# A change to a kernel

A Trainium2 kernel in raw Bass. Each change is traced through the code before it is run; then its result is given, and at the end why.

## The inputs

From the reference program:

~~~python
D_MODEL = 1024
BATCH = 1
SEQ = 256
DEPTH = 2
HEAD_DIM = 64
N_Q_A = 16
N_KV_A = 2
GROUP_A = N_Q_A // N_KV_A
WINDOW = 128
BLOCK = 128
N_H_B = 16
ROT_DIM = HEAD_DIM // 4
ROPE_THETA = 500000.0
D_FF = -(-8 * D_MODEL // (3 * 256)) * 256
N_MIXERS = 2
N_A = (DEPTH + 1) // 2
N_B = DEPTH // 2
QKV_A = (N_Q_A + 2 * N_KV_A) * HEAD_DIM
QKV_B = 3 * N_H_B * HEAD_DIM
EPS = 1e-6
DEPTH_2 = 1
D_MIX = D_MODEL
D_A = D_MIX // 2
D_B = D_MIX - D_A
N_HEADS_A = 8
HEAD_DIM_A = D_A // N_HEADS_A
N_GROUPS_B = 8
GROUP_DIM_B = D_B // N_GROUPS_B
CHUNK = 128
CONV_WIDTH = 31
D_IN = 2 * D_A + 2 * D_B
D_FF_2 = -(-8 * D_MODEL // (3 * 256)) * 256
N_MOD = 6
_drawn_inputs = setup_inputs
def setup_inputs(seed=0):
    out = dict(first_inputs(seed))
    for name, value in second_inputs(seed + 1).items():
        if name != "x":
            out[name + "_2"] = value
    return out
def setup_inputs(seed=0):
    import zlib
    import numpy as np
    out = dict(_drawn_inputs(seed))
    spreads = {}
    factors = {'ada_b': 3.793,
     'norm1_g': 4.121,
     'q_norm_a': 8.0,
     'k_norm_a': 8.0,
     'sinks_a': 6.178,
     'b_in_2': 6.057,
     'a_ln_g_2': 18.811,
     'a_ln_b_2': 43.473,
     'b_conv_b_2': 4.953,
     'b_gn_g_2': 7.866,
     'b_gn_b_2': 40.211,
     'out_norm_a_g_2': 3.547,
     'out_norm_b_g_2': 2.994,
     'a_spatial_b_2': 4.201,
     'norm2_g_2': 4.137,
     'ada_f_b_2': 2.717}
    for name, (base, spread) in spreads.items():
        noise = np.random.default_rng([zlib.crc32(name.encode()), seed]).standard_normal(out[name].shape)
        drawn = base * np.exp(spread * noise) if base else spread * noise
        out[name] = __import__('jax').numpy.asarray(drawn.astype(out[name].dtype))
    for name, factor in factors.items():
        out[name] = (out[name] * factor).astype(out[name].dtype)
    return out
~~~

## The kernel

This version passes the check below. Parts that the changes do not touch are left out, as marked.

~~~python
from contextlib import ExitStack
import numpy as np
import concourse.bass as bass
from concourse import mybir
F32 = mybir.dt.float32
F32R = mybir.dt.float32r
BF16 = mybir.dt.bfloat16
I32 = mybir.dt.int32
ALU = mybir.AluOpType
ACT = mybir.ActivationFunctionType
AX_X = mybir.AxisListType.X
P = 128
D = 1024
T = 256
KT = D // P
HD = 64
DFF = 2816
FT = DFF // P
# ... lines 19 to 25 stand in the diff
ROT = HD // 4
SCALE = HD ** -0.5
NEG = -1e30
UNITS = [("qkv_a", 5), ("wo_a", 4), ("gu0", 22), ("dn0", 11), ("qkv_b", 12), ("wo_b", 4), ("gu1", 22),
         ("dn1", 11), ("w_in", 8), ("w_out", 4), ("gu2", 22), ("dn2", 11)]
BANKS = [("qkv_a", 2), ("wo_a", 2), ("gu0", 11), ("dn0", 3), ("qkv_b", 6), ("wo_b", 2), ("gu1", 11),
         ("dn1", 3), ("w_in", 4), ("w_out", 2), ("gu2", 11), ("dn2", 3)]
def starts(counts):
    at, out = 0, {}
    for name, n in counts:
        out[name] = at
        at += n
    return out
# ... lines 39 to 49 stand in the diff
MODS_BY_OUT = [6, 18, 30]
MODS_BY_DOWN = [12, 24, 36]
QA_GROUPS = [[0], [1, 2, 3, 4], [5, 6, 7, 8]]
QA_ROWS = [8, 0, 1, 2, 3, 4, 5, 6, 7]
QA_PRODUCT = [0, 4, 5, 6, 7, 0, 1, 2, 3]
ROWS = [("ada_b", 96), ("ada_b_2", 48), ("ada_f_b", 16), ("norm2_g", 16), ("norm1_g_2", 8),
        ("norm2_g_2", 8), ("norm_f_g", 8), ("b_in_2", 16), ("b_conv_b_2", 4), ("b_gn_g_2", 4),
        ("b_gn_b_2", 4), ("out_norm_a_g_2", 4), ("out_norm_b_g_2", 4), ("gap", 20),
        ("norm1_g", 16), ("q_norm_a", 1), ("k_norm_a", 1), ("b_conv_w_2", 4 * CONV)]
COL = starts(ROWS)
N_ROWS = sum(n for _, n in ROWS)
# ... lines 61 to 81 left out
C_INVF, C_ROPE, C_KEEP, C_EPS, C_HALFPI, C_ONE = range(6)
# ... lines 83 to 90 left out
    for base in (0, HD):
# ... lines 92 to 101 left out
    for base in (0, HD):
# ... lines 103 to 125 left out
def build(nc, a, out):
    ctx = ExitStack()
    with ctx:
        def sb(name, shape, dt=F32, stack=ctx):
            return stack.enter_context(nc.sbuf_tensor(name, shape, dt))
        def ps(name, shape):
            return ctx.enter_context(nc.psum_tensor(name, shape, F32))
        def sem(name):
            return ctx.enter_context(nc.semaphore(name))
# ... lines 135 to 140 left out
        XH = sb("XH", [P, KT, T], F32R)
        XL = sb("XL", [P, KT, T], F32R)
        TMP = sb("TMP", [P, KT, T])
        CONST = sb("CONST", [P, K_W])
        VC = sb("VC", [P, N_ROWS])
        MOD = sb("MOD", [P, 160])
        COND = sb("COND", [P, 2 * KT])
        PART = sb("PART", [P, 16 * (40 - FOLDED)])
        COEF = sb("COEF", [P, KT])
        STD = sb("STD", [P, 2])
        RSTD = sb("RSTD", [P, 2])
# ... lines 152 to 158 left out
        with s1:
# ... lines 160 to 176 left out
            QRS = sb("QRS", [P, 3, 16], F32, s1)
# ... lines 178 to 181 left out
            SM = sb("SM", [P, 2, 6, 4], F32, s1)
# ... lines 183 to 194 left out
        s3 = ExitStack()
        with s3:
            Y0 = sb("Y0", [P, 4, CONV - 1 + T], F32, s3)
            CV = sb("CV", [P, 4, T], F32, s3)
            UG = sb("UG", [P, 4, T], F32, s3)
            VX = sb("VX", [P, 2, DA], F32, s3)
            WSP = sb("WSP", [P, 8, P], F32, s3)
            TRIL = sb("TRIL", [P, P], F32, s3)
            WT = sb("WT", [P, 8, P], F32, s3)
            BSB = sb("BSB", [P, 4, P], F32, s3)
            LNG = sb("LNG", [P, DA], F32, s3)
            LNB = sb("LNB", [P, DA], F32, s3)
            BV = sb("BV", [P, DA], F32, s3)
            SG = sb("SG", [P, 4, T], F32, s3)
            VN = sb("VN", [P, 2, DA], F32, s3)
# ... lines 210 to 215 stand in the diff
            UL = sb("UL", [P, KT, T + 2], F32R, s5)
        s4 = ExitStack()
        with s4:
            XO = sb("XO", [P, KT, T], F32, s4)
# ... lines 220 to 225 left out
        M = ps("M", [P, 8, T])
        AUX = ps("AUX", [P, 8, T])
        MB = M[:, :, :].rearrange("p (b h) t -> p b (h t)", h=2)
        AB4 = AUX[:, :, :].rearrange("p (b h) t -> p b (h t)", h=2)
# ... lines 230 to 237 stand in the diff
            return CONST[:, K0["cols"] + i:K0["cols"] + i + 1]
        def vc(name, i, n=1):
            return VC[:, COL[name] + i:COL[name] + i + n]
        def mod(layer, chunk, i, n=1):
            at = layer * 48 + chunk * 8 + i
            return MOD[:, at:at + n]
        IDENT, ROTM, BLK, ONES, TNEG, ONEG = (kc(n) for n in ("ident", "rot", "blk", "ones", "tneg", "oneg"))
        XTOK = TMP[:, :, :].rearrange("p (m a) t -> p m (a t)", m=2)
        landed = [sem(f"landed{i}") for i in range(4)]
        h_ready, l_ready, w_used, bank_done = sem("h_ready"), sem("l_ready"), sem("w_used"), sem("bank_done")
        a_landed = [sem(f"a_landed{i}") for i in range(2)]
        early_landed = [[sem(f"early_landed{i}_{h}") for h in range(2)] for i in range(len(EARLY))]
        a_chain, acc_red, mod_ready, acc_turned, part_ready = (sem(n) for n in ("a_chain", "acc_red", "mod_ready", "acc_turned", "part_ready"))
        x_ready, sq_ready, sq_sum, ssq_ready, std_ready = (sem(n) for n in ("x_ready", "sq_ready", "sq_sum", "ssq_ready", "std_ready"))
        rstd_ready, rstd_spread, coef_ready, t_ready = (sem(n) for n in ("rstd_ready", "rstd_spread", "coef_ready", "t_ready"))
        hh_ready, xin_ready = sem("hh_ready"), sem("xin_ready")
        uh_ready, ul_ready, rb_ready, bi_ready, first_scaled = (sem(n) for n in ("uh_ready", "ul_ready", "rb_ready", "bi_ready", "first_scaled"))
        silu_ready, midf_ready, midh_ready, mid_ready = (sem(n) for n in ("silu_ready", "midf_ready", "midh_ready", "mid_ready"))
        crows_in, const_in, early_rows_in, late_rows_in, x_in, pos_in, misc_in = (
            sem(n) for n in ("crows_in", "const_in", "early_rows_in", "late_rows_in", "x_in", "pos_in", "misc_in"))
        c_turned, cond_ready, rows_turned, vc_ready, x_turned = (sem(n) for n in ("c_turned", "cond_ready", "rows_turned", "vc_ready", "x_turned"))
        masks_ready, ang_v, ang_s, trig_ready, sink_ready, gain_ready = (
            sem(n) for n in ("masks_ready", "ang_v", "ang_s", "trig_ready", "sink_ready", "gain_ready"))
        qa_sq, qa_gain, qa_ssq, qa_std, qa_rs, qa_spread, qa_n, qa_rot, qa_c, qa_t2, qa_q, ks_t, ks_ready, v_turn, v_turned, va_ready = (
            sem(n) for n in ("qa_sq", "qa_gain", "qa_ssq", "qa_std", "qa_rs", "qa_spread", "qa_n", "qa_rot", "qa_c", "qa_t2", "qa_q", "ks_t", "ks_ready", "v_turn", "v_turned", "va_ready"))
        sa_s, sa_m, sa_mr, sa_nm, sa_d, sa_p, sa_e, sa_t, sa_r, sa_pn, sa_tr, sa_ptc, sa_o = (
            sem(n) for n in ("sa_s", "sa_m", "sa_mr", "sa_nm", "sa_d", "sa_p", "sa_e", "sa_t", "sa_r", "sa_pn", "sa_tr", "sa_ptc", "sa_o"))
        qb_ev, sb_z, sb_zp, sb_az, sb_ex, sb_ln, sb_sp, sb_e, sb_a, sb_o = (
# ... lines 266 to 274 stand in the diff
        def kp(w):
            return w.rearrange("(t p) n -> p t n", p=P)
        ada_src = [kp(a["ada_w"][0]), kp(a["ada_w"][1]), kp(a["ada_w_2"][0]), kp(a["ada_f_w"])]
        gate_src = [kp(a["w_gate"][0]), kp(a["w_gate"][1]), kp(a["w_ffn_in_2"][0])[:, :, 0:DFF]]
# ... lines 279 to 282 left out
        in_src, out_src = kp(a["w_in_2"][0]), kp(a["w_out_2"][0])
# ... lines 284 to 296 left out
        def load_rows(engine, tiles, loaded):
            for name, r, n, tile, at in row_pieces():
                if tile not in tiles:
                    continue
                src = a[name]
# ... lines 302 to 314 left out
        def _(sp):
# ... lines 316 to 327 left out
            def ada_block(b):
                ada_load(ada_src[b // 12], 512 * (b % 12), b)
# ... lines 330 to 334 left out
            def load_square(base, k, src, col, half=None):
                unit_free(base, k)
                s, t0 = slot(base, k), 4 * (k % 2 if half is None else half)
                for q in range(2):
                    sp.dma_start(RAW[:, s, 1024 * q:1024 * q + 1024].rearrange("p (t n) -> p t n", t=2),
                                 src[:, t0 + 2 * q:t0 + 2 * q + 2, col:col + 512]).then_inc(landed[s], 16)
            def load_gate_up(layer, base, k, col, i=0):
# ... lines 342 to 345 left out
                sp.dma_start(view[:, :, 256:512], up_src[layer][:, t0:t0 + 4, bass.ds(col, 256)]).then_inc(landed[s], 16)
            def load_down(layer, base, k, row, i=0):
# ... lines 348 to 350 left out
                for q in range(2):
                    sp.dma_start(RAW[:, s, 1024 * q:1024 * q + 1024].rearrange("p (t n) -> p t n", t=1),
                                 down_src[layer][:, bass.ds(rows[q], 1), :]).then_inc(landed[s], 16)
            def feed_forward(layer):
                base, (b0, steps) = U0[f"gu{layer}"], GU_BLOCKS[layer]
                def step(i, before, first):
                    b = b0 + before
                    for k in range(4):
                        load_gate_up(layer, base + 4 * before, k, i * 512 + (512 * before + 256 * (k // 2)), i)
# ... lines 360 to 369 stand in the diff
                for k in range(2):
                    load_down(layer, base, k, 2 * k)
                if 5 in steps:
                    ada_block(GU_BLOCKS[layer][0] + 5)
                with sp.Fori(0, 2) as i:
                    for k in range(2, 6):
                        load_down(layer, base, k, i * 8 + 2 * k, i)
                        if k % 2 == 1 and b0 is not None:
                            b = b0 + k // 4
# ... lines 379 to 401 left out
            for g in range(6):
                for k in range(2):
                    load_square(U0["qkv_b"], 2 * g + k, qkv_b_src, QKV_B_COLS[g])
                if g in (1, 4):
                    ada_block(QKV_B_BLOCKS[g // 3])
            for k in range(4):
                if k == 2:
                    ada_block(QKV_B_BLOCKS[2])
# ... lines 410 to 421 stand in the diff
                sp.dma_start(out[0, m * P:(m + 1) * P, :], OUT[:, m, :]).then_inc(o_stored, 16)
            sp.wait_ge(o_stored, 32)
        @block.gpsimd
        def _(pool):
# ... lines 426 to 430 left out
            def square_sum(n):
# ... lines 432 to 436 left out
                pool.tensor_tensor(SQS[:, :], TMP[:, 0, :], TMP[:, 1, :], ALU.add).then_inc(sq_sum, 1)
                for j in range(2, 4 if n in (0, 6) else KT):
                    pool.wait_ge(sq_ready, KT * n + j + 1)
                    pool.wait_ge(sq_sum, sums_added(n, j - 1))
                    pool.tensor_tensor(SQS[:, :], SQS[:, :], TMP[:, j, :], ALU.add).then_inc(sq_sum, 1)
# ... lines 442 to 444 left out
            pool.dma_start(WSP[:, :, :], a["a_spatial_w_2"][0].rearrange("h t s -> t h s")).then_inc(mx_in, 16)
            pool.dma_start(TRIL[:, :], a["tril"]).then_inc(mx_in, 16)
            for e in range(2):
                pool.dma_start(BSB[HD * e:HD * e + HD, :, :],
                               a["a_spatial_b_2"][0].rearrange("(j e) t -> e j t", e=2)[e].partition_broadcast(HD)).then_inc(mx_in, 16)
# ... lines 450 to 455 stand in the diff
        def _(act):
            act.dma_start(CONST[:, :], a["kept"]).then_inc(const_in, 16)
            act.dma_start(POSI[:, :], a["positions"][0].partition_broadcast(P)).then_inc(pos_in, 16)
            def high(base, k, i=0):
                s = slot(base, k)
                act.wait_ge(landed[s], landed_by(base, k, i))
                if base + k >= 4:
                    act.wait_ge(w_used, base + k - 3 + 4 * i)
                act.activation(WH[:, s, :], RAW[:, s, :], ACT.Copy).then_inc(h_ready, 1)
# ... lines 465 to 602 left out
            def sa_exp(b):
# ... lines 604 to 606 left out
                for e in range(2):
                    for blk, lo, hi in ((0, 0, P), (1, P, 3 * P)):
                        root = 4 * (b % 4) + 2 * blk + e
                        act.activation(PR[:, b % 2, e, lo:hi], MB[:, 2 - 2 * (b % 2) + e, lo:hi], ACT.Exp,
                                       scale=QRS[:, 1 + b // 4, root:root + 1],
                                       bias=SM[:, b % 2, 1, 2 * e + blk:2 * e + blk + 1],
# ... lines 613 to 615 left out
            def sa_divide(b):
                act.wait_ge(sa_r, b + 1)
                p = b % 2
                for e in range(2):
                    for blk, lo, hi in ((0, 0, P), (1, P, 3 * P)):
                        act.activation(PR[:, p, e, lo:hi], PR[:, p, e, lo:hi], ACT.Copy,
                                       scale=SM[:, p, 5, 2 * e + blk:2 * e + blk + 1]).then_inc(sa_pn, 1)
# ... lines 623 to 641 left out
            def qb_copy(g):
                if g % 3 < 2:
                    dst, at = (QB, KB)[g % 3], 4 * (g // 3)
                    for n in range(4):
# ... lines 646 to 651 left out
                        act.activation(dst[:, at + n, :], M[:, 4 * (g % 2) + n, :], ACT.Copy,
                                       scale=SCALE if g % 3 == 0 else 1.0).then_inc(qb_ev, 1)
# ... lines 654 to 702 left out
            sb_high(7)
            feed_forward(1)
            base = U0["w_in"]
            high(base, 0)
# ... lines 707 to 715 stand in the diff
                act.wait_ge(first_scaled, 13 + j)
                act.activation(SG[:, j, :], SG[:, j, :], ACT.Sigmoid, bias=BI[:, j:j + 1]).then_inc(mx_sg, 1)
            high(base, 5)
# ... lines 719 to 775 stand in the diff
                act.wait_ge(o_turned, q + 1)
                act.activation(OUT[:, q // 2, 512 * (q % 2):512 * (q % 2) + 512], MB[:, q, :], ACT.Copy).then_inc(o_copied, 1)
        @block.vector
        def _(dve):
            GAINS = [("norm1_g", 0), ("norm2_g", 0), ("norm1_g", 8), ("norm2_g", 8), ("norm1_g_2", 0),
                     ("norm2_g_2", 0), ("norm_f_g", 0)]
            def low(base, k, i=0):
                s = slot(base, k)
                dve.wait_ge(h_ready, base + k + 1 + 4 * i)
                dve.tensor_tensor(WL[:, s, :], RAW[:, s, :], WH[:, s, :], ALU.subtract).then_inc(l_ready, 1)
            def ada_sum(b, second, i=0, rows=range(KT)):
                for kt in rows:
                    w = EARLY[b if b < len(EARLY) else 0][:, kt, :]
                    scale = COND[:, KT * second + kt:KT * second + kt + 1]
                    if b < len(EARLY):
                        if kt % 4 == 0:
                            dve.wait_ge(early_landed[b][kt // 4], 16)
                    elif kt % 4 == 0:
                        dve.wait_ge(a_landed[kt // 4], 16 * (b + 1 - len(EARLY)) + 16 * i)
                    acc = ACC[:, acc_slot(b), :]
                    if kt == 0 and b > FOLDED:
                        dve.wait_ge(acc_turned, b - FOLDED + i)
                    elif kt == 0 and b >= len(EARLY):
                        dve.wait_ge(acc_red, b)
                    elif kt == 0 and b >= 2:
                        dve.wait_ge(acc_red, b - 1)
                    if kt == 0:
                        dve.tensor_scalar(acc, w, scale, None, ALU.mult).then_inc(a_chain, 1)
                    else:
                        dve.wait_ge(a_chain, 8 * b + kt + 8 * i)
                        dve.scalar_tensor_tensor(out=acc, in0=w, scalar=scale, in1=acc,
                                                 op0=ALU.mult, op1=ALU.add).then_inc(a_chain, 1)
                    if kt == KT - 1 and b >= FOLDED:
                        ada_part(b, i)
# ... lines 810 to 820 left out
            def fold_bias(f):
                b, n = FOLDS[f][0], len(FOLDS[f])
                dve.wait_ge(acc_red, FOLDED + f + 1)
                at = slice(4 * b, 4 * b + 4 * n)
                dve.tensor_tensor(MOD[:, at], ADP[:, 0:4 * n], VC[:, at], ALU.add).then_inc(mod_ready, n)
# ... lines 826 to 890 left out
            def feed_forward(layer, before):
                base, m0 = U0[f"gu{layer}"], FT * layer
                b0, steps = GU_BLOCKS[layer]
# ... lines 894 to 962 left out
                b0 = DN_BLOCKS[layer]
# ... lines 964 to 1011 left out
            for q, part in enumerate(two_pi_parts()):
                dve.wait_ge(ang_v, 4 + q)
                src, dst = (A0, A1) if q % 2 == 0 else (A1, A0)
# ... lines 1015 to 1200 left out
            for q in range(2):
                dve.tensor_tensor(BI[:, 2 * q:2 * q + 2], FIRST_BIAS[q], vc("b_in_2", 12 + 2 * q, 2), ALU.add).then_inc(bi_ready, 1)
            for n in range(4):
                dve.tensor_tensor(SG[:, n, :], FIRST[n][:, 0:T], RB[:, :], ALU.mult).then_inc(first_scaled, 1)
# ... lines 1205 to 1210 stand in the diff
                dve.wait_ge(mx_sg, j + 1)
# ... lines 1212 to 1229 stand in the diff
            dve.wait_ge(mx_y0, 4)
# ... lines 1231 to 1263 stand in the diff
            for m in range(2):
                dve.wait_ge(v_rs, m + 1)
                dve.scalar_tensor_tensor(out=VN[:, m, :], in0=VX[:, m, :], scalar=VST[:, m, 4:5], in1=LNG[:, :],
                                         op0=ALU.mult, op1=ALU.mult).then_inc(v_n, 1)
# ... lines 1268 to 1298 stand in the diff
                else:
                    dve.wait_ge(w_used, U0["w_out"] + 3)
                add_tile(2, 2, n, MODS_BY_OUT[2])
            def before_ffn_mix():
                coefficients(5)
                add_out("w_out", 2, 1)
# ... lines 1305 to 1308 left out
        def _(pe):
# ... lines 1310 to 1313 left out
            def unit(base, k, i, taus, kts, x_of, first, last, by_rows=None, between=None):
                s = slot(base, k)
                pe.wait_ge(l_ready, base + k + 1 + 4 * i)
                width = 2048 // len(kts)
                if by_rows is not None and not last:
                    for q, kt in enumerate(kts):
                        xh, xl = x_of(kt)
                        pe.wait_ge(hh_ready, KT * by_rows + kt + 1)
                        for n, (tau, col) in enumerate(taus):
                            cols = slice(q * width + col, q * width + col + P)
                            pe.matmul(M[:, tau, :], WH[:, s, cols], xh, start=first and q == 0 and tau % 2 == 0, stop=False,
                                      skip_group_check=True)
                            pe.matmul(M[:, tau, :], WL[:, s, cols], xh, start=False, stop=False, skip_group_check=True)
                        pe.wait_ge(xin_ready, KT * by_rows + kt + 1)
                        for n, (tau, col) in enumerate(taus):
                            cols = slice(q * width + col, q * width + col + P)
                            mm = pe.matmul(M[:, tau, :], WH[:, s, cols], xl, start=False, stop=False, skip_group_check=True)
                    mm.then_inc(w_used, 1)
                    return
                pairs = [(q, n) for n in range(len(taus)) for q in range(len(kts))]
                if by_rows is not None:
                    pairs = [(q, n) for q in range(len(kts)) for n in range(len(taus))]
                for at, (q, n) in enumerate(pairs):
                    if by_rows is not None and n == 0:
                        pe.wait_ge(xin_ready, KT * by_rows + kts[q] + 1)
                    tau, col = taus[n]
                    xh, xl = x_of(kts[q])
                    cols = slice(q * width + col, q * width + col + P)
                    ends = last and q == len(kts) - 1
                    mm = three(M[:, tau, :], WH[:, s, cols], WL[:, s, cols], xh, xl,
                               first and q == 0 and tau % 2 == 0, ends)
                    if at == len(pairs) - 1:
                        mm.then_inc(w_used, 1)
                    elif ends and tau % 2 == 1:
                        mm.then_inc(bank_done, 1)
                    if between is not None and q == len(kts) - 1 and n < len(taus) - 1:
                        between[n]()
            def operand(kt):
                return XH[:, kt, :], XL[:, kt, :]
            def group(base, g, st, i=0, fill=None):
                taus = [(4 * st + n, n * P) for n in range(4)]
# ... lines 1355 to 1432 left out
            def token_means(sums, squares, columns, first, last):
                n = columns.shape[1]
                for m in range(2):
                    mm = pe.matmul(sums[:, n * m:n * m + n], squares[:, m * P:(m + 1) * P], columns,
                                   start=first and m == 0, stop=last, skip_group_check=True)
                return mm
            def spread(out_ap, columns, at, step=1):
                for m in range(2):
                    col = columns[:, at + step * m:at + step * m + 1]
                    mm = pe.matmul(out_ap[:, m * P:(m + 1) * P], col.to_broadcast([P, out_ap.shape[0]]), IDENT,
                                   start=True, stop=True, skip_group_check=True)
                return mm
            def feed_forward(layer):
                base, m0 = U0[f"gu{layer}"], FT * layer
                b0, steps = GU_BLOCKS[layer]
# ... lines 1448 to 1558 left out
            unit(base, 3, 0, sets[1], range(0, 4), operand, True, False,
                 between=[lambda: None, lambda: [qa_mean(i) for i in range(1, 5)], lambda: qa_turn(1)])
            ada_reduce(5)
            unit(base, 4, 0, sets[1], range(4, 8), operand, False, True,
                 between=[lambda: qa_turn(2), lambda: qa_turn(3), lambda: qa_turn(4)])
# ... lines 1564 to 1585 left out
            def sa_rows(b):
# ... lines 1587 to 1595 left out
                for e in range(2):
                    mm = pe.matmul(outs[e][:, P:2 * P], VA[:, 1, kv], PT[:, b % 2, e, 2 * P:3 * P], start=False, stop=True,
                                   skip_group_check=True)
# ... lines 1599 to 1742 left out
            unit(U0["wo_b"], 2, 0, last_rows[0], range(4, 8), heads, False, True, by_rows=4)
            unit(U0["wo_b"], 3, 0, last_rows[1], range(4, 8), heads, False, True)
# ... lines 1745 to 1747 left out
            group(base, 1, 1, 0, 6)
            pe.wait_ge(mx_tril, 1)
            pe.wait_ge(mx_sg, 4)
            for h in range(8):
# ... lines 1752 to 1794 stand in the diff
                    mm = token_means(ON_SUMS[turn], TMP[:, 4 * (1 - turn) + j, :], ONES[:, 0:1], j == 0, j == 3)
                mm.then_inc(on_ssq, 1)
# ... lines 1797 to 1826 stand in the diff
                for j in range(KT):
                    if m == 0:
                        pe.wait_ge(xo_ready, j + 1)
                    mm = pe.transpose(M[:, 4 * m + j // 2, (j % 2) * P:(j % 2) * P + P], XO[:, j, m * P:(m + 1) * P], IDENT)
# ... lines 1831 to 1852 left out
~~~

## The check

Each version is built for the chip and then run in the instruction-level simulator with its race detector on. The run must end, and the outputs must be finite and agree with the reference within bounds. A version can fail by a data race, a semaphore race, a deadlock, NaN or inf, wrong values, a read of memory that it has not written, or a refusal by the build. The simulator fills memory that was never written with NaN and refuses most reads of bytes that still belong to an earlier tile. The race detector takes semaphore waits and drains, with what follows from them, as order. Queue order serves between TensorE's matmuls and transposes, except in the row-tile case below; on another engine it does not order a compute instruction's write after an earlier compute instruction's read, whatever the distance. It also counts as data races, when nothing orders them, two engines on one PSUM bank and 32-partition quadrant, reads included; two matmuls from different row tiles of one tiling mode into one bank and quadrant; and two Pool instructions in which different Q7 cores both read or both write the same 16 partitions, the cores being counted from each operand's start partition. A wait on an engine's compute instruction covers its earlier compute instructions. Most reads of SBUF or PSUM bytes last written under another tensor's name are refused, padding included.

## Change 1, to the kernel above

~~~diff
--- before.py
+++ after.py
@@ -19,7 +19,8 @@
 FG = FT // 2
 DA = 512
 CONV = 31
-PE_TAPS = 18
+PE_TAPS = 11
+DVE_TAPS = 15
 DIAGS = 8
 EPS = 1e-6
 THETA = 500000.0
@@ -39,11 +40,10 @@
 STICK_UNITS = [[9], [10], [11], [12], [], [13], [], [14], [], [15], [], [], [], [], [], []]
 U0 = starts(UNITS)
 BD = starts(BANKS)
-GU_BLOCKS = [(11, range(6)), (24, range(6)), (35, range(5))]
+GU_BLOCKS = [(11, range(6)), (24, range(6)), (34, range(6))]
 DN_BLOCKS = [17, 30, None]
 QKV_B_BLOCKS = [21, 22, 23]
 QKV_B_COLS = [0, 1024, 2048, 512, 1536, 2560]
-MIX_BLOCK = 34
 FOLDED = 10
 FOLDS = [range(b, min(b + 4, 40)) for b in range(FOLDED, 40, 4)]
 MODS_BY_NORM = [4, 10, 16, 22, 28, 34, 40]
@@ -210,6 +210,8 @@
             VST = sb("VST", [P, 2, 8], F32, s3)
             GSTD = sb("GSTD", [P, 16], F32, s3)
             GRS = sb("GRS", [P, 16], F32, s3)
+            PP = sb("PP", [P, 2, T], F32, s3)
+            CENT = sb("CENT", [P, P], F32, s3)
         s5 = ExitStack()
         with s5:
             UH = sb("UH", [P, KT, T + 2], F32R, s5)
@@ -230,8 +232,10 @@
         ADP = AUX[:, 6, 0:16]
         FIRST = [AB4[:, 1, 0:T + 2], AB4[:, 2, 0:T + 2], MB[:, 0, 0:T + 2], MB[:, 1, 0:T + 2]]
         FIRST_BIAS = [AB4[:, 1:3, T], MB[:, 0:2, T]]
-        ON_SUMS = [M[:, 1, 0:2], AUX[:, 5, 32:34]]
-        ON_SPREAD = [M[:, 0, :], AUX[:, 4, :]]
+        ON_SUMS = [AUX[:, 5, 32:34], AUX[:, 1, 0:2]]
+        ON_SPREAD = [AUX[:, 4, :], AUX[:, 0, :]]
+        GN_SPREAD = [AUX[:, q, :] for q in (6, 7, 4, 5)]
+        YA = VX[:, :, :].rearrange("p m d -> p (m d)").rearrange("p (j t) -> p j t", t=T)
         def kc(name, n=P):
             return CONST[:, K0[name]:K0[name] + n]
         def cc(i):
@@ -266,9 +270,10 @@
             sem(n) for n in ("qb_ev", "sb_z", "sb_zp", "sb_az", "sb_ex", "sb_ln", "sb_sp", "sb_e", "sb_a", "sb_o"))
         mx_in, mx_tril, mx_wt_t, mx_wt, mx_pad, mx_sg, mx_y0, cv_c, dg_ready, dg_used, cv_ready, ug_ready = (
             sem(n) for n in ("mx_in", "mx_tril", "mx_wt_t", "mx_wt", "mx_pad", "mx_sg", "mx_y0", "cv_c", "dg_ready", "dg_used", "cv_ready", "ug_ready"))
+        cent_ready, pool_product, pool_sum, gn_copied = (sem(n) for n in ("cent_ready", "pool_product", "pool_sum", "gn_copied"))
         v_x, v_g, v_mu, v_c, v_s2, v_sd, v_rs, v_n, v_b = (sem(n) for n in ("v_x", "v_g", "v_mu", "v_c", "v_s2", "v_sd", "v_rs", "v_n", "v_b"))
-        gn_mu, gn_c, gn_sq, gn_var, gn_std, gn_rs, gn_spread, gn_n, yb_ready = (
-            sem(n) for n in ("gn_mu", "gn_c", "gn_sq", "gn_var", "gn_std", "gn_rs", "gn_spread", "gn_n", "yb_ready"))
+        gn_c, gn_sq, gn_var, gn_std, gn_rs, gn_spread, gn_n, yb_ready = (
+            sem(n) for n in ("gn_c", "gn_sq", "gn_var", "gn_std", "gn_rs", "gn_spread", "gn_n", "yb_ready"))
         sp_done, ya_t, ya_ready = sem("sp_done"), sem("ya_t"), sem("ya_ready")
         on_sq, on_ssq, on_std, on_rs, on_spread, on_t = (sem(n) for n in ("on_sq", "on_ssq", "on_std", "on_rs", "on_spread", "on_t"))
         xo_ready, o_turned, o_copied, o_stored = (sem(n) for n in ("xo_ready", "o_turned", "o_copied", "o_stored"))
@@ -360,10 +365,11 @@
                         if k % 2 == 1:
                             col = i * 512 + 512 * (first % 12 + b - first)
                             ada_load(ada_src[first // 12], col, b, i, (k // 2,))
-                step(0, 0, b0)
-                before = 0 if layer == 2 else 1
-                with sp.Fori(1 - before, 5 - before) as i:
-                    step(i, before, b0 + 1)
+                peeled = 2 if layer == 2 else 1
+                for s in range(peeled):
+                    step(0, s, b0 + s)
+                with sp.Fori(peeled - 1, 4) as i:
+                    step(i, 1, b0 + peeled)
                 for k in range(2):
                     load_gate_up(layer, base + 20, k, 5 * 512)
                 base, b0 = U0[f"dn{layer}"], DN_BLOCKS[layer]
@@ -410,12 +416,10 @@
                 load_square(U0["wo_b"], k, wo_b_src, 512 * (k % 2), k // 2)
             feed_forward(1)
             for g in range(4):
-                if g == 3:
-                    ada_block(MIX_BLOCK)
                 for k in range(2):
                     load_square(U0["w_in"], 2 * g + k, in_src, IN_COLS[g])
             for k in range(4):
-                load_square(U0["w_out"], k, out_src, 512 * (k % 2), 1 - k // 2)
+                load_square(U0["w_out"], k, out_src, 512 * (k % 2), k // 2)
             feed_forward(2)
             for m in range(2):
                 sp.wait_ge(o_copied, 2 * m + 2)
@@ -450,6 +454,22 @@
             pool.dma_start(LNG[:, :], a["a_ln_g_2"][0].partition_broadcast(P)).then_inc(mx_in, 16)
             pool.dma_start(LNB[:, :], a["a_ln_b_2"][0].partition_broadcast(P)).then_inc(mx_in, 16)
             pool.dma_start(BV[:, :], a["b_in_2"][0, DA:2 * DA].partition_broadcast(P)).then_inc(mx_in, 16)
+            pool.wait_ge(mx_pad, 1)
+            pool.wait_ge(mx_y0, 4)
+            last_taps = range(PE_TAPS + DVE_TAPS, CONV)
+            for at, k in enumerate(last_taps):
+                for j in range(4):
+                    w = VC[:, COL["b_conv_w_2"] + 4 * k + j:COL["b_conv_w_2"] + 4 * k + j + 1]
+                    if at == 0:
+                        pool.tensor_scalar(TMP[:, j, :], Y0[:, j, k:k + T], w, None, ALU.mult).then_inc(pool_sum, 1)
+                        continue
+                    n = 4 * (at - 1) + j
+                    if n >= 2:
+                        pool.wait_ge(pool_sum, 4 + n - 1)
+                    pool.tensor_scalar(PP[:, n % 2, :], Y0[:, j, k:k + T], w, None, ALU.mult).then_inc(pool_product, 1)
+                    pool.wait_ge(pool_product, n + 1)
+                    pool.wait_ge(pool_sum, n + 1)
+                    pool.tensor_tensor(TMP[:, j, :], TMP[:, j, :], PP[:, n % 2, :], ALU.add).then_inc(pool_sum, 1)
             for n in range(5, 7):
                 square_sum(n)
         @block.scalar
@@ -707,9 +727,12 @@
             high(base, 1)
             norm(4, base)
             act.preload_act_table(ACT.Sigmoid)
-            def diagonal(k, slot_, i=0):
-                w = COL["b_conv_w_2"] + slot_ % 4
-                act.activation(WSP[:, slot_, :], IDENT, ACT.Copy, scale=VC[:, bass.ds(k * 4 + w, 1)]).then_inc(dg_ready, 1)
+            def diagonals(k):
+                for j in range(4):
+                    if k >= 2:
+                        act.wait_ge(dg_used, 4 * (k - 2) + j + 1)
+                    w = COL["b_conv_w_2"] + 4 * k + j
+                    act.activation(WSP[:, 4 * (k % 2) + j, :], CENT[:, :], ACT.Copy, scale=VC[:, w:w + 1]).then_inc(dg_ready, 1)
             high(base, 4)
             for j in range(4):
                 act.wait_ge(bi_ready, 8)
@@ -719,57 +742,65 @@
             act.wait_ge(mx_wt_t, 1)
             for q in range(2):
                 act.activation(WT[:, 4 * q:4 * q + 4, :], AB4[:, q, :].rearrange("p (h t) -> p h t", h=4), ACT.Copy).then_inc(mx_wt, 1)
-            for q in range(DIAGS):
-                diagonal(q // 4, q)
             high(base, 6)
             high(base, 7)
-            with act.Fori(1, PE_TAPS // 2) as i:
-                for q in range(DIAGS):
-                    act.wait_ge(dg_used, i * DIAGS + (q - DIAGS + 1))
-                    diagonal(i * 2 + q // 4, q)
-            act.preload_act_table(ACT.Sqrt)
-            for j in range(4):
-                act.wait_ge(gn_c, j + 1)
-                act.activation(TMP[:, 4 + j, :], CV[:, j, :], ACT.Square).then_inc(gn_sq, 1)
-            act.wait_ge(gn_var, 1)
-            act.activation(GSTD[:, :], AUX[:, 5, 0:16], ACT.Sqrt, bias=cc(C_EPS)).then_inc(gn_std, 1)
             act.preload_act_table(ACT.Gelu)
-            high(U0["w_out"], 0)
+            act.wait_ge(cent_ready, 1)
+            for k in range(2):
+                diagonals(k)
             for m in range(2):
                 act.wait_ge(v_x, m + 1)
                 act.activation(VN[:, m, :], VX[:, m, :], ACT.Gelu, accum_out=VST[:, m, 0:1]).then_inc(v_g, 1)
-            high(U0["w_out"], 1)
+            high(U0["w_out"], 0)
             for m in range(2):
                 act.wait_ge(v_c, m + 1)
                 act.activation(VN[:, m, :], VX[:, m, :], ACT.Square, accum_out=VST[:, m, 2:3]).then_inc(v_s2, 1)
             for m in range(2):
                 act.wait_ge(v_s2, m + 1)
                 act.activation(VST[:, m, 3:4], VST[:, m, 2:3], ACT.Sqrt, scale=1.0 / DA, bias=cc(C_EPS)).then_inc(v_sd, 1)
-            for j in range(4):
-                act.wait_ge(gn_n, j + 1)
-                act.activation(SG[:, j, :], CV[:, j, :], ACT.Silu, scale=vc("b_gn_g_2", j), bias=vc("b_gn_b_2", j)).then_inc(yb_ready, 1)
-            for j in range(4):
-                act.wait_ge(yb_ready, j + 1)
-                act.activation(TMP[:, 4 + j, :], SG[:, j, :], ACT.Square).then_inc(on_sq, 1)
+            act.preload_act_table(ACT.Gelu)
             for j in range(4):
                 wait_tile("w_in", 3, j, base + 7)
                 act.activation(UG[:, j, :], M[:, 4 + j, :], ACT.Gelu, bias=vc("b_in_2", j)).then_inc(ug_ready, 1)
-            def out_norm(turn):
-                q = 1 - turn
+            act.preload_act_table(ACT.Sqrt)
+            high(U0["w_out"], 1)
+            def squares(turn, rows, ready):
+                for j in range(4):
+                    act.wait_ge(ready, j + 1)
+                    act.activation(TMP[:, 4 * (1 - turn) + j, :], rows[:, j, :], ACT.Square).then_inc(on_sq, 1)
+            def out_root(turn):
                 act.wait_ge(on_ssq, turn + 1)
                 if turn == 1:
                     act.wait_ge(on_rs, 1)
                 act.activation(STD[:, :], ON_SUMS[turn], ACT.Sqrt, scale=float(D // DA), bias=cc(C_EPS)).then_inc(on_std, 1)
+            def out_highs(turn):
                 for j in range(4):
                     act.wait_ge(on_t, 4 * turn + j + 1)
-                    act.activation(XH[:, 4 * q + j, :], TMP[:, 4 * q + j, :], ACT.Copy).then_inc(hh_ready, 1)
-            out_norm(0)
+                    act.activation(XH[:, 4 * turn + j, :], TMP[:, 4 * (1 - turn) + j, :], ACT.Copy).then_inc(hh_ready, 1)
+            for k in range(2, 6):
+                diagonals(k)
+            squares(0, UG, ya_ready)
+            diagonals(6)
+            out_root(0)
+            diagonals(7)
+            diagonals(8)
+            out_highs(0)
+            diagonals(9)
+            diagonals(10)
             high(U0["w_out"], 2)
             high(U0["w_out"], 3)
             for j in range(4):
-                act.wait_ge(ya_ready, j + 1)
-                act.activation(TMP[:, j, :], UG[:, j, :], ACT.Square).then_inc(on_sq, 1)
-            out_norm(1)
+                act.wait_ge(gn_c, j // 2 + 1)
+                act.activation(TMP[:, j, :], AUX[:, j, :], ACT.Square).then_inc(gn_sq, 1)
+            act.wait_ge(gn_var, 1)
+            act.activation(GSTD[:, :], AUX[:, 5, 0:16], ACT.Sqrt, bias=cc(C_EPS)).then_inc(gn_std, 1)
+            act.preload_act_table(ACT.Silu)
+            for j in range(4):
+                act.wait_ge(gn_n, j + 1)
+                act.activation(SG[:, j, :], CV[:, j, :], ACT.Silu, scale=vc("b_gn_g_2", j), bias=vc("b_gn_b_2", j)).then_inc(yb_ready, 1)
+            squares(1, SG, yb_ready)
+            out_root(1)
+            out_highs(1)
             feed_forward(2)
             norm(6)
             for q in range(4):
@@ -1205,6 +1236,7 @@
             dve.wait_ge(mx_in, 112)
             dve.tensor_tensor(WSP[:, :, :], WSP[:, :, :], TRIL[:, :].unsqueeze(1).to_broadcast([P, 8, P]), ALU.mult).then_inc(mx_tril, 1)
             dve.memset(Y0[:, :, 0:CONV - 1], 0.0).then_inc(mx_pad, 1)
+            dve.tensor_tensor(CENT[:, :], IDENT, BLK, ALU.subtract).then_inc(cent_ready, 1)
             low(base, 4)
             low(base, 5)
             for j in range(4):
@@ -1212,18 +1244,13 @@
                 wait_tile("w_in", 1, j, base + 3)
                 dve.scalar_tensor_tensor(out=Y0[:, j, CONV - 1:], in0=M[:, 4 + j, :], scalar=vc("b_in_2", 8 + j), in1=SG[:, j, :],
                                          op0=ALU.add, op1=ALU.mult).then_inc(mx_y0, 1)
-            low(base, 6)
-            low(base, 7)
-            fold_bias(5)
             def tap(k, j):
-                at = bass.ds(k, T) if not isinstance(k, int) else slice(k, k + T)
-                w = COL["b_conv_w_2"] + j
-                return Y0[:, j, at], VC[:, bass.ds(k * 4 + w, 1)]
+                return Y0[:, j, k:k + T], vc("b_conv_w_2", 4 * k + j)
             def taps(lo, hi):
-                with dve.Fori(lo, hi) as k:
+                for k in range(lo, hi):
                     for j in range(4):
-                        src, w = tap(k, j)
-                        dve.wait_ge(cv_c, k * 4 + (j - 3 - 4 * PE_TAPS))
+                        src, w = tap(PE_TAPS + k, j)
+                        dve.wait_ge(cv_c, 4 * k + j - 3)
                         dve.scalar_tensor_tensor(out=CV[:, j, :], in0=src, scalar=w, in1=CV[:, j, :],
                                                  op0=ALU.mult, op1=ALU.add).then_inc(cv_c, 1)
             dve.wait_ge(mx_pad, 1)
@@ -1231,33 +1258,25 @@
             for j in range(4):
                 src, w = tap(PE_TAPS, j)
                 dve.tensor_scalar(CV[:, j, :], src, w, vc("b_conv_b_2", j), ALU.mult, ALU.add).then_inc(cv_c, 1)
-            taps(PE_TAPS + 1, CONV)
-            ada_sum(MIX_BLOCK, 1)
-            for j in range(4):
-                dve.wait_ge(dg_used, 4 * PE_TAPS - 2 + 2 * (j // 2))
-                dve.wait_ge(cv_c, 4 * (CONV - PE_TAPS))
-                dve.tensor_tensor(CV[:, j, :], CV[:, j, :], AUX[:, j, :], ALU.add).then_inc(cv_ready, 1)
-            for j in range(4):
-                dve.wait_ge(gn_mu, j // 2 + 1)
-                dve.tensor_tensor(CV[:, j, :], CV[:, j, :], AUX[:, j, :], ALU.subtract).then_inc(gn_c, 1)
-            low(U0["w_out"], 0)
+            taps(1, 3)
+            low(base, 6)
+            low(base, 7)
+            fold_bias(5)
+            taps(3, 4)
             for m in range(2):
                 if m == 0:
                     dve.wait_ge(bank_done, BD["w_in"] + 3)
                 else:
                     dve.wait_ge(w_used, base + 6)
                 dve.tensor_tensor(VX[:, m, :], MB[:, m, :], BV[:, :], ALU.add).then_inc(v_x, 1)
-            dve.wait_ge(gn_std, 1)
-            dve.reciprocal(GRS[:, :], GSTD[:, :]).then_inc(gn_rs, 1)
+            taps(4, 5)
             for m in range(2):
                 dve.wait_ge(v_g, m + 1)
                 dve.tensor_scalar(VST[:, m, 1:2], VST[:, m, 0:1], 1.0 / DA, None, ALU.mult).then_inc(v_mu, 1)
             for m in range(2):
                 dve.wait_ge(v_mu, m + 1)
                 dve.tensor_scalar(VX[:, m, :], VN[:, m, :], VST[:, m, 1:2], None, ALU.subtract).then_inc(v_c, 1)
-            for j in range(4):
-                dve.wait_ge(gn_spread, j // 2 + 1)
-                dve.tensor_tensor(CV[:, j, :], CV[:, j, :], AUX[:, j, :], ALU.mult).then_inc(gn_n, 1)
+            taps(5, 7)
             for m in range(2):
                 dve.wait_ge(v_sd, m + 1)
                 dve.reciprocal(VST[:, m, 4:5], VST[:, m, 3:4]).then_inc(v_rs, 1)
@@ -1268,31 +1287,51 @@
             for m in range(2):
                 dve.wait_ge(v_n, m + 1)
                 dve.tensor_tensor(VN[:, m, :], VN[:, m, :], LNB[:, :], ALU.add).then_inc(v_b, 1)
-            low(U0["w_out"], 1)
+            low(U0["w_out"], 0)
+            taps(7, 10)
+            for j in range(4):
+                dve.wait_ge(sp_done, j // 2 + 1)
+                bias = BSB[:, j, :].unsqueeze(1).to_broadcast([P, 2, P])
+                dve.tensor_tensor(YA[:, j, :].rearrange("p (c t) -> p c t", c=2), AUX[:, 4 + j, :].rearrange("p (c t) -> p c t", c=2),
+                                  bias, ALU.add).then_inc(ya_t, 1)
+            for j in range(4):
+                dve.wait_ge(ya_t, j + 1)
+                dve.wait_ge(ug_ready, j + 1)
+                dve.tensor_tensor(UG[:, j, :], YA[:, j, :], UG[:, j, :], ALU.mult).then_inc(ya_ready, 1)
+            taps(10, 13)
+            def out_recip(turn):
+                dve.wait_ge(on_std, turn + 1)
+                dve.reciprocal(RSTD[:, :], STD[:, :]).then_inc(on_rs, 1)
             def out_norm(turn, rows, name):
                 q = 1 - turn
-                dve.wait_ge(on_std, turn + 1)
-                dve.reciprocal(RSTD[:, :], STD[:, :]).then_inc(on_rs, 1)
                 dve.wait_ge(on_spread, turn + 1)
                 for j in range(4):
                     dve.scalar_tensor_tensor(out=TMP[:, 4 * q + j, :], in0=rows[:, j, :], scalar=vc(name, j), in1=ON_SPREAD[turn],
                                              op0=ALU.mult, op1=ALU.mult).then_inc(on_t, 1)
                 for j in range(4):
                     dve.wait_ge(hh_ready, KT * 7 + 4 * turn + j + 1)
-                    dve.tensor_tensor(XL[:, 4 * q + j, :], TMP[:, 4 * q + j, :], XH[:, 4 * q + j, :], ALU.subtract).then_inc(xin_ready, 1)
-            out_norm(0, SG, "out_norm_b_g_2")
+                    dve.tensor_tensor(XL[:, 4 * turn + j, :], TMP[:, 4 * q + j, :], XH[:, 4 * turn + j, :], ALU.subtract).then_inc(xin_ready, 1)
+            out_recip(0)
+            taps(13, DVE_TAPS)
+            low(U0["w_out"], 1)
+            out_norm(0, UG, "out_norm_a_g_2")
+            for j in range(4):
+                dve.wait_ge(cv_c, 4 * DVE_TAPS)
+                dve.wait_ge(pool_sum, 4 * (CONV - PE_TAPS - DVE_TAPS - 1) + j + 1)
+                dve.tensor_tensor(CV[:, j, :], CV[:, j, :], TMP[:, j, :], ALU.add).then_inc(cv_ready, 1)
             low(U0["w_out"], 2)
             for j in range(4):
-                dve.wait_ge(sp_done, j // 2 + 1)
-                bias = BSB[:, j, :].unsqueeze(1).to_broadcast([P, 2, P])
-                dve.tensor_tensor(TMP[:, j, :].rearrange("p (c t) -> p c t", c=2), AUX[:, j, :].rearrange("p (c t) -> p c t", c=2),
-                                  bias, ALU.add).then_inc(ya_t, 1)
+                dve.wait_ge(gn_c, j // 2 + 1)
+                dve.tensor_copy(CV[:, j, :], AUX[:, j, :]).then_inc(gn_copied, 1)
+            low(U0["w_out"], 3)
+            dve.wait_ge(gn_std, 1)
+            dve.reciprocal(GRS[:, :], GSTD[:, :]).then_inc(gn_rs, 1)
             for j in range(4):
-                dve.wait_ge(ya_t, j + 1)
-                dve.wait_ge(ug_ready, j + 1)
-                dve.tensor_tensor(UG[:, j, :], TMP[:, j, :], UG[:, j, :], ALU.mult).then_inc(ya_ready, 1)
-            low(U0["w_out"], 3)
-            out_norm(1, UG, "out_norm_a_g_2")
+                dve.wait_ge(gn_spread, j // 2 + 1)
+                dve.wait_ge(gn_copied, j + 1)
+                dve.tensor_tensor(CV[:, j, :], CV[:, j, :], GN_SPREAD[j], ALU.mult).then_inc(gn_n, 1)
+            out_recip(1)
+            out_norm(1, SG, "out_norm_b_g_2")
             for n in range(4):
                 if n < 2:
                     dve.wait_ge(bank_done, BD["w_out"] + 1)
@@ -1752,43 +1791,29 @@
                 mm = pe.transpose(AB4[:, h // 4, (h % 4) * P:(h % 4) * P + P], WSP[:, h, :], IDENT)
             mm.then_inc(mx_wt_t, 1)
             fold_reduce(5)
-            pe.wait_ge(mx_wt, 2)
-            pe.wait_ge(mx_pad, 1)
-            pe.wait_ge(mx_y0, 4)
-            def two_taps(i, k0, first, last):
-                for q in range(DIAGS):
-                    j, k = q % 4, q // 4
-                    pe.wait_ge(dg_ready, i * DIAGS + (4 * k0 + q + 1))
-                    rows = Y0[:, j, bass.ds(i * 2 + (k0 + k), T)] if not isinstance(i, int) else Y0[:, j, k0 + k:k0 + k + T]
-                    pe.matmul(AUX[:, j, :], WSP[:, q, :], rows, start=first and k == 0 and j % 2 == 0, stop=last and k == 1,
-                              skip_group_check=True).then_inc(dg_used, 1)
-            two_taps(0, 0, True, False)
-            with pe.Fori(1, PE_TAPS // 2 - 1) as i:
-                two_taps(i, 0, False, False)
-            two_taps(0, PE_TAPS - 2, False, True)
-            pe.wait_ge(mx_sg, 4)
             outs = [(MB[:, m, :], True) for m in range(2)]
             values(base, 4, range(0, 4), 0, 512, outs, True, False)
-            for j in range(4):
-                pe.wait_ge(cv_ready, 2 + 2 * (j // 2))
-                mm = pe.matmul(AUX[:, j, :], BLK, CV[:, j, :], start=True, stop=True, skip_group_check=True)
-                if j % 2 == 1:
-                    mm.then_inc(gn_mu, 1)
             values(base, 5, range(4, 8), 0, 512, outs, False, True)
-            for j in range(4):
-                pe.wait_ge(gn_sq, j + 1)
-                mm = token_means(AUX[:, 5, 4 * j:4 * j + 4], TMP[:, 4 + j, :], BLK[:, 0:P:HD], j == 0, True)
-            mm.then_inc(gn_var, 1)
             taus = [(4 + n, n * P) for n in range(4)]
+            pe.wait_ge(mx_y0, 4)
             unit(base, 6, 0, taus, range(0, 4), operand, True, False)
-            pe.wait_ge(gn_rs, 1)
-            pe.wait_ge(gn_c, 4)
+            unit(base, 7, 0, taus, range(4, 8), operand, False, True)
+            pe.wait_ge(mx_wt, 2)
+            pe.wait_ge(mod_ready, FOLDS[5][-1] + 1)
+            pe.wait_ge(v_b, 2)
             for j in range(4):
                 for e in range(2):
-                    mm = spread(AUX[HD * e:HD * e + HD, j, :], GRS, 4 * j + e, 2)
+                    h = 2 * j + e
+                    for c in range(2):
+                        mm = pe.matmul(AUX[HD * e:HD * e + HD, 4 + j, c * P:(c + 1) * P], VN[:, c, HD * h:HD * h + HD], WT[:, h, :],
+                                       start=True, stop=True, skip_group_check=True)
                 if j % 2 == 1:
-                    mm.then_inc(gn_spread, 1)
-            unit(base, 7, 0, taus, range(4, 8), operand, False, True)
+                    mm.then_inc(sp_done, 1)
+            def tap(k):
+                for j in range(4):
+                    pe.wait_ge(dg_ready, 4 * k + j + 1)
+                    pe.matmul(AUX[:, j, :], WSP[:, 4 * (k % 2) + j, :], Y0[:, j, k:k + T], start=k == 0 and j % 2 == 0, stop=False,
+                              skip_group_check=True).then_inc(dg_used, 1)
             def out_norm(turn):
                 for j in range(4):
                     pe.wait_ge(on_sq, 4 * turn + j + 1)
@@ -1797,30 +1822,43 @@
             def out_spread(turn):
                 pe.wait_ge(on_rs, turn + 1)
                 spread(ON_SPREAD[turn], RSTD, 0).then_inc(on_spread, 1)
-            pe.wait_ge(v_x, 2)
+            def group_sums():
+                for j in range(4):
+                    pe.wait_ge(gn_sq, j + 1)
+                    mm = token_means(AUX[:, 5, 4 * j:4 * j + 4], TMP[:, j, :], BLK[:, 0:P:HD], j == 0, True)
+                mm.then_inc(gn_var, 1)
+            def group_spread():
+                pe.wait_ge(gn_rs, 1)
+                for j in range(4):
+                    for e in range(2):
+                        mm = spread(GN_SPREAD[j][HD * e:HD * e + HD, :], GRS, 4 * j + e, 2)
+                    if j % 2 == 1:
+                        mm.then_inc(gn_spread, 1)
+            for k in range(6):
+                tap(k)
             out_norm(0)
-            pe.wait_ge(gn_n, 4)
-            pe.wait_ge(v_b, 2)
+            for k in range(6, 8):
+                tap(k)
+            out_spread(0)
+            for k in range(8, PE_TAPS):
+                tap(k)
             for j in range(4):
-                for e in range(2):
-                    h = 2 * j + e
-                    for c in range(2):
-                        mm = pe.matmul(AUX[HD * e:HD * e + HD, j, c * P:(c + 1) * P], VN[:, c, HD * h:HD * h + HD], WT[:, h, :],
-                                       start=True, stop=True, skip_group_check=True)
+                pe.wait_ge(cv_ready, j + 1)
+                mm = pe.matmul(AUX[:, j, :], CENT[:, :], CV[:, j, :], start=False, stop=True, skip_group_check=True)
                 if j % 2 == 1:
-                    mm.then_inc(sp_done, 1)
-                if j == 1:
-                    out_spread(0)
+                    mm.then_inc(gn_c, 1)
             base = U0["w_out"]
             sets = [[(n, n * P) for n in range(4)], [(4 + n, n * P) for n in range(4)]]
+            pe.wait_ge(v_x, 2)
             pe.wait_ge(xin_ready, KT * 7 + 4)
-            unit(base, 0, 0, sets[0], range(4, 8), operand, True, False)
-            out_norm(1)
+            unit(base, 0, 0, sets[0], range(0, 4), operand, True, False, between=[lambda: None, group_sums, lambda: None])
+            group_spread()
             pe.wait_ge(ug_ready, 4)
-            unit(base, 1, 0, sets[1], range(4, 8), operand, True, False, between=[lambda: out_spread(1), lambda: None, lambda: None])
+            unit(base, 1, 0, sets[1], range(0, 4), operand, True, False, between=[lambda: None, lambda: None, lambda: out_norm(1)])
+            out_spread(1)
             pe.wait_ge(xin_ready, KT * 8)
-            unit(base, 2, 0, sets[0], range(0, 4), operand, False, True)
-            unit(base, 3, 0, sets[1], range(0, 4), operand, False, True)
+            unit(base, 2, 0, sets[0], range(4, 8), operand, False, True)
+            unit(base, 3, 0, sets[1], range(4, 8), operand, False, True)
             feed_forward(2)
             norm(6)
             for m in range(2):
~~~

### Trace

1. The hunks, in order.
- Constants: PE_TAPS 18 to 11, DVE_TAPS 15; the other 5 taps go to Pool.
- GU_BLOCKS[2] becomes (34, range(6)); MIX_BLOCK goes.
- PP (2 KiB) and CENT (512 B) are added at the end of s3.
- ON_SUMS and ON_SPREAD move into AUX; GN_SPREAD is AUX rows 6, 7, 4, 5; YA views VX.
- Semaphores cent_ready, pool_product, pool_sum, gn_copied are added; gn_mu is dropped.
- SP: the layer-2 peel, no mix block, w_out halves swapped.
- Pool: taps into TMP[0:4].
- ACT: diagonals from CENT, and a new order.
- DVE: unrolled taps, CENT, YA, sum with TMP, copy of AUX into CV.
- PE: new order, taps and CENT product into AUX rows 0..3, group sums inside w_out.

2. SP peel. For layer 2, `step(0, s, b0 + s)` loads block 34 at column 512*10 and block 35 at 512*11 of ada_src[2]. The loop `sp.Fori(peeled - 1, 4)` runs i = 1..3 with before 1, b = 35, first = 36. The column is i*512 + 512*(0 + 35 - 36), so 0, 512, 1024 of ada_src[3], blocks 36..38. The `5 in steps` branch adds 39. Gate units are base+4+4i, i.e. 8..19, at columns 1024 and up. For layers 0 and 1 the numbers are the old ones. The other engines' feed_forward bodies are left out, so their use of range(6) is not judged.

3. Tap split. PE takes 0..10, DVE 11..25, Pool 26..30: 31 in all. DVE waits `4 * k + j - 3`: for k=1, j=0 that is 1, the first write of CV[0]; for k=14, j=3 it is 56, the write at k=13. The total is 60 = 4*DVE_TAPS, which the sum waits for.

4. Pool counts. First tap: pool_sum 4. For n=2 the wait is 5, which is add 0, the last reader of PP[0]. For n=15 it is 18, add 13. `pool_sum, n + 1` for n=4 is 5, add 0 into TMP[0]. The final count is 20, and DVE waits 17+j, the last add of row j. Are Pool's writes of TMP[0:4] ordered after norm 4's readers? Pool waits mx_y0 of 4. DVE increments it after `wait_tile("w_in", 1, j, base + 3)`, behind PE operands and their xin_ready, so the TMP reads are complete. Pool itself touches no PSUM here.

5. CENT is IDENT minus BLK, written by DVE, and ACT waits cent_ready before reading it. The scale is per input partition, so the product is the centred tap. WSP overwriting: ACT waited mx_wt_t, which covers the transposes. Later slots wait dg_used `4*(k-2)+j+1`: for k=2, j=0 that is 1; for k=10, j=3 it is 36, tap 8. PP and CENT are each written before they are read.

6. Is there a cycle of waits? PE's values need low(4) and low(5), issued before the Y0 work. Units 6 and 7 need low(6) and low(7), after DVE taps that need only Y0. mod_ready 34 comes from fold_bias(5), whose reduce precedes on PE. v_b needs ACT's VN work, which waits only on DVE. PE taps 0..5 need diagonals 0..5, and diagonal 5 needs tap 3. squares(0) needs ya_ready, from sp_done. out_root(0) comes after diagonal 6, which needs tap 4; PE sums after tap 5. out_spread(0) follows tap 7, with diagonal 7 issued earlier. out_highs(0) needs on_t, and DVE reaches it after taps 13..14. Diagonals 9 and 10 follow, then cv_ready and the CENT product. No cycle in the printed lines.

7. XH rows. out_highs(0) writes XH 0..3 and out_norm(0) writes XL 0..3 while units 6 and 7 read XH. ACT waits on_t, behind on_spread, a PE instruction issued after unit 7, and a wait covers the earlier ones. The w_out halves match: units 0 and 1 use kts 0..3 with half k//2 = 0.

8. AUX accumulation. tap(0) starts at j=0 and j=2, so banks 0 and 1 are each cleared once; j=1 and j=3 find clear bits. The Trainium skill's PSUM page says `first_mm` clears the whole bank in the quadrants written; ON_SUMS[0] and ON_SPREAD[0] are rows 5 and 4, bank 2, so the open groups in banks 0 and 1 survive. Writing bank 2 in out_norm(0) follows on_sq, which follows ya_ready and so DVE's ya_t reads of rows 4..7. The spatial product waits mod_ready, so the ADP read in bank 3 is over.

9. YA overlays VX. The ACT Square read of VX precedes v_sd, which DVE waited for; DVE's own v_n read is waited for through v_n before v_b. Closed by `dve.wait_ge(v_n, m + 1)`.

10. The readers of the centred sum. PE ends rows 0,1 with gn_c 1 and rows 2,3 with gn_c 2. ACT then has `act.wait_ge(gn_c, j // 2 + 1)` and `act.activation(TMP[:, j, :], AUX[:, j, :], ACT.Square)`. DVE has `dve.wait_ge(gn_c, j // 2 + 1)` and `dve.tensor_copy(CV[:, j, :], AUX[:, j, :])`. For j=0 both are released by the same count 1, and both read AUX row 0, bank 0, all four quadrants. Does anything else order them?

11. ACT side: before the squares come diagonals(10), high(w_out,2) and high(w_out,3). Their waits are landed, w_used and dg_used, none of which follows a DVE copy. After them there is gn_c alone. gn_copied is waited for only by DVE, before the GN_SPREAD product.
DVE side: before the copies, low(w_out,2) waits h_ready for unit 2, which precedes the squares on ACT. Nothing waits gn_sq before the copy; gn_std is waited for after all four copies and after low(w_out,3). So neither a copy follows a square nor the reverse. Even j=2 against j=0 would only move banks; j=0 against j=0 or 1 stays in bank 0. The old code read AUX from DVE only at this point.

12. The Trainium skill on PSUM says a ScalarE read together with a VectorE read on one bank and quadrant collides, reads against reads included; the check's detector counts it as a data race. Disjoint columns do not help.

13. Remaining places. ON_SUMS[1] in bank 0 is written after on_sq of 8, behind yb_ready, gn_n and gn_copied, so the copies are over. The group sums in AUX row 5 follow gn_sq, behind cv_ready, hence after DVE's read of ON_SPREAD[0]. GN_SPREAD rows 4 and 5 follow gn_rs, after ACT read row 5. These close.

14. Weighing. Counts, WSP reuse and deadlock close on the printed lines. The one fault is the pair of unordered reads of AUX banks 0 and 1 by ACT and DVE, with no semaphore path on any schedule. The run would otherwise give right values, so the forecast is a data race reported as a PSUM bank conflict.

Verdict before the run: it fails with a data race (chance of passing: 5 in 100).

### Result

The version failed with a data race.

~~~text
PsumBankConflict: PSUM bank conflict (core 0): Activation READ(AUX) and the earlier DVE READ(AUX) both use PSUM bank 4, partitions 0-31, and nothing orders them: the earlier instruction is DVE instruction #977 and engine Activation is only synchronized with DVE instructions through #972.
Prior Instruction I-4919 : DVE TensorCopy wait:S[gn_c]>=1 out=[dt.float32@CV_set+256:[[1024, 128], [1, 256]]] in=[dt.float32@AUX_set+256:[[2048, 128], [1, 256]]]  update:S[gn_copied]++1
Current Instruction I-2427 : ACT Activation wait:S[gn_c]>=1 out=[dt.float32@TMP_set:[[2048, 128], [1, 256]]] in=[dt.float32@AUX_set:[[2048, 128], [1, 256]], 0, 1, 0] func=ActivationFunctionType.Square  update:S[gn_sq]++1
~~~

## Trying a fix

Steps 10 to 12 found this. PSUM bank 4 is AUX bank 0; Activation's Square and DVE instruction #977, a TensorCopy of AUX row 1, both wait only `gn_c` of 1. Activation knows DVE through #972. Squaring the `CV` copy after `gn_copied` removes Activation's PSUM read and keeps both results.

~~~diff
--- before.py
+++ after.py
@@ -791,6 +791,6 @@
             high(U0["w_out"], 3)
             for j in range(4):
-                act.wait_ge(gn_c, j // 2 + 1)
-                act.activation(TMP[:, j, :], AUX[:, j, :], ACT.Square).then_inc(gn_sq, 1)
+                act.wait_ge(gn_copied, j + 1)
+                act.activation(TMP[:, j, :], CV[:, j, :], ACT.Square).then_inc(gn_sq, 1)
             act.wait_ge(gn_var, 1)
             act.activation(GSTD[:, :], AUX[:, 5, 0:16], ACT.Sqrt, bias=cc(C_EPS)).then_inc(gn_std, 1)
~~~

Row j of `CV` holds the centred sum once `gn_copied` reaches j + 1, and DVE's earlier reads of `TMP` are then over. DVE overwrites `CV` only behind `gn_spread`, `gn_rs` and `gn_std`, hence after the squares. The copies follow `low(U0["w_out"], 2)`, whose `high` precedes the squares, so no cycle arises. No space is added. The remaining risk is a hidden second fault, chiefly the new layer-2 split meeting left-out bodies. Chance of passing: 85 in 100.

The patched version passed the check.

The pass confirms that no unordered access is left here and that the left-out layer-2 bodies fit the new split, which the forecast had named as a risk; the patched version was not run on a chip. The patch cures the fault. It gives up the overlap of a row's square with its copy. Waiting for `gn_sq` of `2 * (j // 2) + 2` before each copy would also order the reads.

## Why change 1 failed

The deciding rule, in the check and in the Trainium skill's PSUM page, is that two engines must not touch one bank and quadrant unordered, reads included.

Before the change ACT squared `CV` after gn_c, which DVE itself raised there, so of the two only DVE read AUX rows 0 to 3 at this point.

A chip would be harmed where the reads overlap: the skill page reports PSUM_COLLISION and mostly wrong data for ScalarE against VectorE reads.

The trace in hindsight. Steps 10 to 12 decided it and hold.

Step 13 is false in "written after on_sq of 8": the first write of ON_SUMS[1] waits 4*1+0+1 = 5. Its conclusion holds, because gn_n comes from DVE products behind all four copies.

Step 6's "waits only on DVE" is incomplete: `high(U0["w_out"], 0)` stands on ACT before the VN squares and waits landed and w_used. The w_used count it needs is reached by w_in unit 4, which PE issues before its v_b wait, so no cycle follows.

Step 2 left the other engines' feed_forward open and step 4 leaned on norm 4's unprinted lines; the patched version, with both unchanged, passes the check, which settles them for the simulator. Step 14's "would otherwise give right values" is supported by that same pass.

To carry over. When a change makes a second engine read a PSUM result that another engine also reads, check that the two reads are ordered with each other per bank and quadrant, not merely both behind the same producer's semaphore.
